# A change to a kernel

A Trainium2 kernel in Tile for eight cores. Each change is traced through the code before it is run; then its result is given, and at the end why.

## The inputs

From the reference program:

~~~python
D_MODEL = 1024
BATCH = 1
SEQ = 1024
DEPTH = 1
DEC_BATCH = 1
DEC_SEQ = 2048
PAST_LEN = 128
D_MIX = 2 * D_MODEL
D_FOURIER = D_MIX // 4
N_FGROUPS = 8
F_GROUP = D_FOURIER // N_FGROUPS
D_SSM = D_MIX - D_FOURIER
HEAD_DIM = 64
N_HEADS = D_SSM // HEAD_DIM
N_BC_GROUPS = 4
HEADS_PER_GROUP = N_HEADS // N_BC_GROUPS
D_STATE = 128
D_CONV = 5
CONV_PAD = D_CONV // 2
CONV_DIM = D_SSM + 2 * N_BC_GROUPS * D_STATE
CHUNK = 128
D_PLE = 256
D_IN_PROJ = 2 * D_FOURIER + D_SSM + CONV_DIM + 2 * N_HEADS
EPS = 1e-6
kernel_name = 'hybrid_fnet_ssd_bidir_encoder'
_drawn_inputs = setup_float32
def setup_float32(seed: int = 0) -> dict:
    key = jax.random.key(0)
    ks = jax.random.split(key, 20)
    nrm = jax.random.normal
    return {
        'x_prompt': nrm(ks[0], (BATCH, SEQ, D_MODEL), jnp.float32),
        'x_sample': nrm(ks[1], (DEC_BATCH, DEC_SEQ, D_MODEL), jnp.float32),
        'p_prompt': nrm(ks[2], (DEPTH, BATCH, SEQ, D_PLE), jnp.float32),
        'p_sample': nrm(ks[3], (DEPTH, DEC_BATCH, DEC_SEQ, D_PLE), jnp.float32),
        'norm_w': 1.0 + 0.02 * nrm(ks[4], (DEPTH, D_MODEL), jnp.float32),
        'w_in': nrm(ks[5], (DEPTH, D_MODEL, D_IN_PROJ), jnp.float32) * D_MODEL ** -0.5,
        'w_fmix': nrm(ks[6], (DEPTH, N_FGROUPS, F_GROUP, F_GROUP), jnp.float32) * F_GROUP ** -0.5,
        'conv_w': nrm(ks[7], (DEPTH, D_CONV, CONV_DIM), jnp.float32) * D_CONV ** -0.5,
        'conv_b': 0.02 * nrm(ks[8], (DEPTH, CONV_DIM), jnp.float32),
        'a_log_f': jnp.log(jax.random.uniform(ks[9], (DEPTH, N_HEADS), jnp.float32, 1.0, 16.0)),
        'a_log_b': jnp.log(jax.random.uniform(ks[10], (DEPTH, N_HEADS), jnp.float32, 1.0, 16.0)),
        'dt_bias_f': _dt_bias(ks[11]),
        'dt_bias_b': _dt_bias(ks[12]),
        'd_skip': 1.0 + 0.1 * nrm(ks[13], (DEPTH, N_HEADS), jnp.float32),
        'ssd_norm_w': 1.0 + 0.02 * nrm(ks[14], (DEPTH, D_SSM), jnp.float32),
        'w_out': nrm(ks[15], (DEPTH, D_MIX, D_MODEL), jnp.float32) * D_MIX ** -0.5,
        'w_ple_in': nrm(ks[16], (DEPTH, D_PLE, D_MODEL), jnp.float32) * D_PLE ** -0.5,
        'w_ple_gate': nrm(ks[17], (DEPTH, D_MODEL, D_MODEL), jnp.float32) * D_MODEL ** -0.5,
        'final_norm_w': 1.0 + 0.02 * nrm(ks[18], (D_MODEL,), jnp.float32),
    }
def setup_float32(seed=0):
    import zlib
    import numpy as np
    out = dict(_drawn_inputs(seed))
    spreads = {}
    factors = {'norm_w': 3.143,
     'conv_b': 9.105,
     'ssd_norm_w': 16.015,
     'final_norm_w': 8.399,
     'd_skip': 8.0}
    for name, (base, spread) in spreads.items():
        noise = np.random.default_rng([zlib.crc32(name.encode()), seed]).standard_normal(out[name].shape)
        drawn = base * np.exp(spread * noise) if base else spread * noise
        out[name] = __import__('jax').numpy.asarray(drawn.astype(out[name].dtype))
    for name, factor in factors.items():
        out[name] = (out[name] * factor).astype(out[name].dtype)
    return out
def setup_inputs():
    return {k: jnp.asarray(v).astype(jnp.bfloat16) for k, v in setup_float32(0).items()}
~~~

## The kernel

This version passes the check below. Parts that the changes do not touch are left out, as marked.

~~~python
import numpy as np
import ml_dtypes
import concourse.bass as bass
import concourse.tile as tile
from concourse import mybir
BF = mybir.dt.bfloat16
F32 = mybir.dt.float32
ACTF = mybir.ActivationFunctionType
ALU = mybir.AluOpType
PSUM = bass.MemoryType.PSUM
EPS = 1e-6
ALLC = [list(range(8))]
def input_shard_spec():
    return {}
def _consts(nc):
# ... lines 16 to 19 left out
    masks = nc.inline_tensor(m.astype(bf), name="c_masks")
# ... lines 21 to 33 left out
    return masks, dft, dftp, chan
def kernel(tc, ins, outs):
    nc = tc.nc
    V, S, G, T = nc.vector, nc.scalar, nc.gpsimd, nc.tensor
# ... lines 38 to 42 left out
    es = ExitStack()
    with es:
        const = es.enter_context(tc.sbuf_pool(name="const", bufs=1))
        ov = es.enter_context(tc.sbuf_pool(name="ov", bufs=1))
        work = es.enter_context(tc.sbuf_pool(name="work", bufs=2))
        psA = es.enter_context(tc.psum_pool(name="psA", bufs=2))
        psB = es.enter_context(tc.psum_pool(name="psB", bufs=2))
        psC = es.enter_context(tc.psum_pool(name="psC", bufs=2))
        psD = es.enter_context(tc.psum_pool(name="psD", bufs=2))
        KB = 1024
        W = ov.tile([128, 8, 774], BF, name="W", offset=56 * KB)
        win = ins["w_in"]
        xTs = {}
        def load_xT(o, b):
            xT = ov.tile([128, 8, 512], BF, name="xT", bufs=2, offset=69 * KB)
            nc.sync.dma_start_transpose(out=xT[:], in_=o.x[0, b * 512:(b + 1) * 512, :])
            xTs[o.q, b] = xT
        xtoks = {}
        def load_xtok(o, b, eng=None):
            for i in range(4):
                xt = xtoks[o.q, b, i] = const.tile([128, 1024], BF, name="xtok", bufs=4)
                (eng or nc.sync).dma_start(out=xt[:], in_=o.x[0, b * 512 + i * 128:b * 512 + (i + 1) * 128, :])
        def wseg(eng, o, n, src):
            eng.dma_start(out=W[:, :, o:o + n],
                          in_=win[0, :, bass.ds(src, n)].rearrange("(k p) n -> p k n", p=128))
        class Q:
            pass
        qs = []
        for q, (xn, pn, N, si) in enumerate(seqs):
            o = Q()
            o.x, o.p, o.N, o.nch, o.nb, o.q = ins[xn], ins[pn], N, N // 128, N // 512, q
            qs.append(o)
        P, M = qs
        normw = const.tile([128, 8], BF, name="normw")
        normwf = const.tile([128, 8], F32, name="normwf")
        masks = const.tile([128, 6, 128], BF, name="masks")
        U, LO, SUF, PRE, ID, ONE = [masks[:, i, :] for i in range(6)]
        nh = const.tile([128, 4], F32, name="nh")
        def wscale(lo, hi):
            for k in range(8):
                V.tensor_scalar(W[:, k, lo:hi], W[:, k, lo:hi], normwf[:, k:k + 1], None, ALU.mult)
        def load_start():
            load_xT(M, 0)
            nc.scalar.dma_start(out=normw[:], in_=ins["norm_w"][0, :].rearrange("(k p) -> p k", p=128),
                                allow_slow_non_contiguous=True)
            load_xtok(M, 0, nc.scalar)
            wseg(nc.scalar, 0, 128, 2560 + 192 * pid)
            nc.scalar.dma_start(out=masks[:], in_=c_masks[:])
            wseg(nc.sync, 128, 64, 2560 + 128 + 192 * pid)
            wseg(nc.sync, 192, 64, 512 + 64 * pid)
            wseg(nc.sync, 256, 128, 4096 + 128 * grp)
            wseg(nc.sync, 384, 128, 4608 + 128 * grp)
            wseg(nc.sync, 512, 192, 1024 + 192 * pid)
            wseg(nc.sync, 704, 64, 64 * pid)
            wseg(nc.sync, 768, 3, 5120 + 3 * pid)
            wseg(nc.sync, 771, 3, 5144 + 3 * pid)
            V.tensor_copy(normwf[:], normw[:])
            G.memset(nh[:], -0.5)
            wscale(0, 128)
            wscale(128, 256)
            wscale(256, 384)
            wscale(384, 512)
            wscale(512, 774)
        dtb = Aneg = dsk = cwT = cbr = diag = Gm = None
        def setup2():
            nonlocal dtb, Aneg, dsk, cwT, cbr, diag
            cwr = const.tile([5, 448], BF, name="cwr")
            cw = ins["conv_w"]
            cb = ins["conv_b"]
            csegs = [(0, 192, 192 * pid), (192, 128, 1536 + 128 * grp), (320, 128, 2048 + 128 * grp)]
            cbr = const.tile([1, 448], BF, name="cbr")
            for o, n, src in csegs:
                G.dma_start(out=cwr[:, o:o + n], in_=cw[0, :, bass.ds(src, n)])
                G.dma_start(out=cbr[:, o:o + n], in_=cb[0:1, bass.ds(src, n)])
            cwT = const.tile([128, 4, 6], F32, name="cwT")
            diag = const.tile([128, 4, 5, 128], BF, name="diag")
            for i, (o, n) in enumerate([(0, 128), (128, 64), (192, 128), (320, 128)]):
                pt = psB.tile([128, 2, 8], BF, tag="b", name="pt_cw")
                T.transpose(pt[0:n, 0, 0:5], cwr[:, o:o + n], masks[0:5, 4, 0:5])
                T.transpose(pt[0:n, 1, 0:1], cbr[:, o:o + n], masks[0:1, 4, 0:1])
# ... lines 123 to 129 stand in the diff
                            in_=ins[nm][0:1, bass.ds(3 * pid, 3)].partition_broadcast(128))
            dtb = const.tile([128, 6], F32, name="dtb")
            V.tensor_copy(dtb[:], hv[:, 0:6])
            Aneg = const.tile([128, 6], F32, name="Aneg")
            S.activation(Aneg[:], hv[:, 6:12], ACTF.Exp)
            V.tensor_scalar(Aneg[:], Aneg[:], -1.0, None, ALU.mult)
            dsk = const.tile([128, 3], F32, name="dsk")
            V.tensor_copy(dsk[:], hv[:, 12:15])
        def setup3():
            nonlocal Gm
            wf = const.tile([64, 64], BF, name="wf")
            G.dma_start(out=wf[:], in_=ins["w_fmix"][0, bass.ds(pid, 1), :, :].rearrange("o c d -> (o c) d"))
            chan = const.tile([64, 128], BF, name="chan")
            G.dma_start(out=chan[:], in_=c_chan[:])
            pg = psB.tile([128, 128], F32, tag="b", name="pg")
            T.matmul(pg[64:128, 0:64], chan[:, 0:64], wf[:], start=True, stop=True)
            T.matmul(pg[64:128, 64:128], chan[:, 64:128], wf[:], start=True, stop=True)
            Gm = const.tile([128, 2, 4, 256], BF, name="Gm")
            lay = [[(0, 1), (0, 1), (1, 1), (1, 1)], [(0, 1), (1, 1), (1, 1), (0, -1)],
                   [(0, 1), (0, -1), (1, 1), (1, -1)], [(0, 1), (1, -1), (1, 1), (0, 1)]]
            for q, N in enumerate((1024, 2048)):
                for c in range(4):
                    for i, (w, sg) in enumerate(lay[c]):
                        S.mul(Gm[64:128, q, c, 64 * i:64 * i + 64], pg[64:128, 64 * w:64 * w + 64],
                                        float(sg) / float(np.sqrt(N)))
        dft = ov.tile([128, 4, 4, 2, 512], BF, name="dft", offset=0)
        dftp = const.tile([128, 4, 2, 2, 256], BF, name="dftp")
        wple = const.tile([128, 2, 1024], BF, name="wple")
        ssw = const.tile([128, 16], BF, name="ssw")
        fnw = const.tile([128, 1024], BF, name="fnw")
        L = {}
        def load_dft():
            for c in range(4):
                nc.sync.dma_start(out=dft[:, c], in_=c_dft[:, c])
            nc.sync.dma_start(out=dftp[:], in_=c_dftp[:])
        def load_small():
            G.memset(ssw[:], 1.0)
            snv = ins["ssd_norm_w"][0, :].rearrange("(r f) -> f r", f=192)
            sswv = ssw[:].rearrange("p (r two) -> p r two", two=2)
            nc.sync.dma_start(out=sswv[:, :, 0], in_=snv[0:128, :], allow_slow_non_contiguous=True)
            nc.sync.dma_start(out=sswv[0:64, :, 1], in_=snv[128:192, :], allow_slow_non_contiguous=True)
            nc.sync.dma_start(out=wple[:], in_=ins["w_ple_in"][0].rearrange("(k p) n -> p k n", p=128))
            nc.sync.dma_start(out=fnw[:], in_=ins["final_norm_w"][:].unsqueeze(0).partition_broadcast(128))
        def load_wout():
            wout = L["wout"] = ov.tile([128, 16, 1024], BF, name="wout", offset=0)
            wo = ins["w_out"]
            for r in range(8):
                b = 512 + 192 * r
                nc.sync.dma_start(out=wout[:, 2 * r, :], in_=wo[0, b:b + 128, :])
                nc.sync.dma_start(out=wout[0:64, 2 * r + 1, :], in_=wo[0, b + 128:b + 192, :])
                nc.sync.dma_start(out=wout[64:128, 2 * r + 1, :], in_=wo[0, 64 * r:64 * r + 64, :])
        def load_wgate():
            wgate = L["wgate"] = ov.tile([128, 8, 1024], BF, name="wgate", offset=32 * KB)
            nc.sync.dma_start(out=wgate[:], in_=ins["w_ple_gate"][0].rearrange("(k p) n -> p k n", p=128))
        for o in qs:
            q, N = o.q, o.N
            off = 32 * KB
            def big(shape, dt, name, nbytes):
                nonlocal off
                if q == 0:
                    return const.tile(shape, dt, name=name)
                t = ov.tile(shape, dt, name=name, offset=off)
                off += nbytes
                return t
            o.C = big([128, N], BF, f"C{q}", 2 * N)
            o.u = big([128, N + 4], BF, f"u{q}", 2 * N + 64)
            o.sz = big([128, o.nch, 256], BF, f"sz{q}", 512 * o.nch)
            o.Sb = big([128, o.nch, 192], BF, f"Sb{q}", 384 * o.nch)
            V.memset(o.u[:, 0:2], 0.0)
            V.memset(o.u[:, N + 2:N + 4], 0.0)
            o.dt = const.tile([128, o.nch, 6], F32, name=f"dt{q}")
            o.a = const.tile([128, o.nch, 6], BF, name=f"a{q}")
            o.ey = const.tile([128, o.nch, 6], F32, name=f"ey{q}")
            o.dec = const.tile([128, o.nch, 6], F32, name=f"dec{q}")
# ... lines 204 to 232 stand in the diff
                S.copy(dst, src)
            pend.clear()
        def in_proj(o, b):
            rstd, rrow = o.rs[b]
            xT = xTs[o.q, b]
            pr = o.pr[b] = const.tile([128, 3, 516], BF, name="projr", bufs=3)
            if b == 0:
                V.memset(pr[:, :, 0:2], 0.0)
            else:
                G.tensor_copy(pr[:, :, 0:2], o.pr[b - 1][:, :, 512:514])
            if b == o.nb - 1:
                V.memset(pr[:, :, 514:516], 0.0)
            for t in range(4):
                pp = psA.tile([128, 512], F32, tag="a", name="pp")
                for k in range(8):
# ... lines 248 to 255 stand in the diff
                for k in range(8):
                    T.matmul(pp[:], xT[:, k, i * 128:(i + 1) * 128], W[:, k, 512:774], start=(k == 0), stop=(k == 7))
# ... lines 258 to 267 stand in the diff
                pc = psB.tile([128, 512], F32, tag="b", name="pc")
                for k in range(5):
                    T.matmul(pc[:], diag[:, 2 + t, k, :], pr[:, 1 + t, k:k + 512],
                             start=(k == 0), stop=(k == 4))
                if t == 0:
                    o.B[b] = work.tile([128, 512], BF, name="Bc")
                    dst = o.B[b][:]
# ... lines 275 to 280 stand in the diff
                pc = psB.tile([128, 192], F32, tag="b", name="pcx")
                T.matmul(pc[:], masks[0:1, 5, :], cbr[:, 0:192], start=True, stop=False, skip_group_check=True)
                for k in range(5):
                    T.matmul(pc[:, 0:128], pr[:, 0, i * 128 + k:i * 128 + k + 128], diag[:, 0, k, :],
                             start=False, stop=(k == 4), skip_group_check=True)
                for k in range(5):
# ... lines 287 to 293 stand in the diff
                hs = slice(3 * d, 3 * d + 3)
                T.matmul(pd[:, 0, :, hs], m_in, o.a[:, cs, hs], start=True, stop=True, skip_group_check=True)
                T.matmul(pd[:, 1, :, hs], m_ex, o.a[:, cs, hs], start=True, stop=True, skip_group_check=True)
            T.matmul(pd[:, 2], ONE, o.a[:, cs, :], start=True, stop=True, skip_group_check=True)
            S.activation(o.ey[:, cs, :], pd[:, 0], ACTF.Exp)
            S.activation(o.dec[:, cs, :], pd[:, 2], ACTF.Exp)
            wgt = work.tile([128, 4, 2, 6], BF, name="wgt")
            S.activation(wgt[:, :, 1, :], pd[:, 1], ACTF.Exp)
            V.tensor_tensor(wgt[:, :, 1, :], wgt[:, :, 1, :], o.dt[:, cs, :], ALU.mult)
            V.tensor_copy(wgt[:, :, 0, :], o.dt[:, cs, :])
            pb = psB.tile([128, 4, 128], BF, tag="b", name="pb")
            for i in range(4):
                c = b * 4 + i
                T.transpose(pb[:, i, :], o.B[b][:, i * 128:(i + 1) * 128], ID)
            Bt = work.tile([128, 4, 128], BF, name="Bt")
            S.copy(Bt[:], pb[:])
            pcb = psC.tile([128, 4, 128], F32, tag="c", name="pcb")
            for i in range(4):
                c = b * 4 + i
                T.matmul(pcb[:, i, :], o.B[b][:, i * 128:(i + 1) * 128], o.C[:, c * 128:(c + 1) * 128],
                         start=True, stop=True)
            cbm = work.tile([128, 4, 2, 128], BF, name="cbm")
            V.tensor_tensor(cbm[:], pcb[:].unsqueeze(2).to_broadcast([128, 4, 2, 128]),
                            masks[:, 0:2, :].unsqueeze(1).to_broadcast([128, 4, 2, 128]), ALU.mult)
# ... lines 318 to 333 stand in the diff
                V.tensor_tensor(GG[:], E[:].unsqueeze(1).to_broadcast([128, 2, 3, 128]),
                                cbm[:, i].unsqueeze(2).to_broadcast([128, 2, 3, 128]), ALU.mult)
                XX = work.tile([128, 2, 6, 64], BF, name="XX")
                xsv = o.xs[b][:, i, :].rearrange("p (h d) -> p h d", h=3)
                V.tensor_tensor(XX[:].rearrange("p v (d h) e -> p (v d) h e", d=2),
                                xsv.unsqueeze(1).to_broadcast([128, 4, 3, 64]),
                                wgt[:, i].rearrange("p v (d h) -> p (v d) h", d=2).unsqueeze(3).to_broadcast([128, 4, 3, 64]),
# ... lines 341 to 349 stand in the diff
                    for d in range(2):
                        T.matmul(py[:, 64 * h:64 * h + 64], GG[:, d, h, :], XX[:, 0, 3 * d + h, :],
                                 start=False, stop=(d == 1), skip_group_check=True)
                yd = o.ysend[:, c, 0:192]
                if c == 0:
# ... lines 355 to 362 stand in the diff
                if c < o.nch - 1:
                    for h in range(3):
                        hs = slice(64 * h, 64 * h + 64)
                        V.scalar_tensor_tensor(o.hf[:, hs], o.hf[:, hs], o.dec[:, c, h:h + 1], pS[:, hs],
                                               ALU.mult, ALU.add)
                    o.Hf = work.tile([128, 192], BF, name="Hf")
# ... lines 369 to 385 stand in the diff
            for c in range(4):
                for kh in range(nkt // 2):
                    pz = psB.tile([128, 2, 256], F32, tag="b", name="pz")
                    for kt in range(2):
                        s0 = 2 + c + 512 * (2 * kh + kt)
                        T.matmul(pz[:, kt], o.u[64:128, s0:s0 + 509:4], Gm[64:128, o.q, c, :], start=True, stop=True)
                    if (c + kh) % 2:
                        S.copy(Z[:, c, 2 * kh:2 * kh + 2, :], pz[:])
                    else:
                        V.tensor_copy(Z[:, c, 2 * kh:2 * kh + 2, :], pz[:])
        def fourierK(o):
            nkt = o.N // 512
            Z = o.Z
            tab = dft if nkt == 4 else dftp
            for j in range(nkt):
                pf = psB.tile([128, 256], F32, tag="b", name="pf")
                for half in range(2):
                    lst = [(c, kt, s) for c in ((0, 2), (1, 3))[half] for kt in range(nkt) for s in range(2)]
                    for n, (c, kt, s) in enumerate(lst):
                        k0 = 128 * j
                        T.matmul(pf[:, 128 * half:128 * half + 128],
                                 tab[:, c, kt, s, k0:k0 + 128],
                                 Z[:, c, kt, 128 * s:128 * s + 128],
# ... lines 409 to 418 stand in the diff
            if c == o.nch - 1:
                V.tensor_copy(o.hb[:], o.Sb[:, c, :])
            else:
                for h in range(3):
                    hs = slice(64 * h, 64 * h + 64)
                    V.scalar_tensor_tensor(o.hb[:, hs], o.hb[:, hs], o.dec[:, c, 3 + h:4 + h], o.Sb[:, c, hs],
# ... lines 425 to 430 stand in the diff
                hstep(o, hi - 1)
                hstep(o, hi - 2)
            for c in range(hi - 1, lo - 1, -1):
                ys = o.ysend[:, c, 0:192]
                hstep(o, c - 2)
                if c < o.nch - 1:
                    po = psD.tile([128, 3, 64], F32, tag="d", name="po")
                    T.matmul(po[:].rearrange("p h d -> p (h d)"), o.C[:, c * 128:(c + 1) * 128],
                             o.Hb.pop(c)[:], start=True, stop=True)
                    t = work.tile([128, 3, 64], BF, name="tb")
# ... lines 441 to 446 stand in the diff
                S.activation(sqs[:], o.ysend[:, c, 0:192], ACTF.Square,
                             accum_out=o.ysend[:, c, 256:258].bitcast(F32))
        def a2a(o, half, rnd):
            if rnd == 1:
                Y = work.tile([128, 8, 258], BF, name="Y", bufs=1)
            else:
                Y = ov.tile([128, 8, 258], BF, name="YA", offset=64 * KB)
            with tc.collective(replica_groups=ALLC, shared_outs=[Y[:]], sems=1) as cc:
                (recv,) = cc.sems
                inc = cc.remote_dma_broadcast_einops(Y[:].bitcast(mybir.dt.int32), o.ysend[:, 8 * half:8 * half + 8, :].bitcast(mybir.dt.int32), remote_sem=recv,
                                                     rearrange="R p S f -> S p R f")
                cc.wait_inc(recv, 16, acquire=[Y[:]])
            return Y
        def body(late, o, half, Y):
            wout, wgate = L["wout"], L["wgate"]
            xr = ov.tile([128, 1024], BF, name="xr", offset=83 * KB)
            row = (8 * half + pid) * 128
            nc.sync.dma_start(out=xr[:], in_=o.x[0, bass.ds(row, 128), :])
            pr = late.tile([128, 256], BF, name="pr", bufs=1)
            nc.sync.dma_start(out=pr[:], in_=o.p[0, 0, bass.ds(row, 128), :])
            sv = Y[:, :, 256:258].bitcast(F32).rearrange("p (g t) o -> p g (t o)", t=2)
            gs = late.tile([128, 4], F32, name="gs")
            V.tensor_tensor(gs[:], sv[:, :, 0], sv[:, :, 1], ALU.add)
            V.tensor_scalar(gs[:], gs[:], 1.0 / 384, EPS, ALU.mult, ALU.add)
# ... lines 471 to 476 stand in the diff
                for i in range(4):
                    kk = q4 * 4 + i
# ... lines 479 to 484 stand in the diff
                T.transpose(pt[:, i, :], pr[:, 128 * i:128 * i + 128], ID)
            S.copy(pT[:], pt[:])
            h = ov.tile([128, 1024], F32, name="h", offset=73 * KB)
            hb = ov.tile([128, 1024], BF, name="hbf", tag="hbf", offset=79 * KB)
            for n in range(2):
                ns = slice(512 * n, 512 * n + 512)
                ph = psA.tile([128, 512], F32, tag="a", name="ph")
                for k in range(16):
# ... lines 493 to 498 stand in the diff
                for i in range(4):
# ... lines 500 to 505 stand in the diff
                pg2 = psA.tile([128, 512], F32, tag="a", name="pg2")
                for k in range(8):
                    T.matmul(pg2[:], hT[:, k, :], wgate[:, k, ns], start=(k == 0), stop=(k == 7))
                gt = ov.tile([128, 512], F32, name="gt", offset=81 * KB)
                S.activation(gt[:], pg2[:], ACTF.Tanh, scale=0.5)
                pl = psC.tile([128, 512], F32, tag="c", name="pl")
                for k in range(2):
                    T.matmul(pl[:], pT[:, k, :], wple[:, k, ns], start=(k == 0), stop=(k == 1))
# ... lines 514 to 526 stand in the diff
                (recv,) = cc.sems
                cc.remote_dma_broadcast_einops(og_t[:], om[:], remote_sem=recv, repeat="R p f -> S p R f")
# ... lines 529 to 591 stand in the diff
~~~

## The check

Each version is built for the chip and then run in the instruction-level simulator with its race detector on. The run must end, and the outputs must be finite and agree with the reference within bounds. A version can fail by a data race, a semaphore race, a deadlock, NaN or inf, wrong values, a read of memory that it has not written, or a refusal by the build. The simulator fills memory that was never written with NaN and refuses most reads of bytes that still belong to an earlier tile. Tile gives a tile its slot at its first write; tiles of one tag take their slots in the order in which the code first writes them, while other ready work may be reordered; a deadlock over slots is found when the kernel is built.

## Change 1, to the kernel above

~~~diff
--- before.py
+++ after.py
@@ -123,7 +123,7 @@
                 V.tensor_copy(cwT[0:n, i, 0:5], pt[0:n, 0, 0:5])
                 V.tensor_copy(cwT[0:n, i, 5:6], pt[0:n, 1, 0:1])
                 for k in range(5):
-                    G.tensor_scalar(diag[0:n, i, k, 0:n], masks[0:n, 4, 0:n], cwT[0:n, i, k:k + 1], None, ALU.mult)
+                    V.tensor_scalar(diag[0:n, i, k, 0:n], masks[0:n, 4, 0:n], cwT[0:n, i, k:k + 1], None, ALU.mult)
             hv = const.tile([128, 15], BF, name="hv")
             for i, nm in enumerate(["dt_bias_f", "dt_bias_b", "a_log_f", "a_log_b", "d_skip"]):
                 G.dma_start(out=hv[:, 3 * i:3 * i + 3],
@@ -204,29 +204,34 @@
             o.hf = const.tile([128, 192], F32, name=f"hf{q}")
             o.hb = const.tile([128, 192], F32, name=f"hb{q}")
             o.ysend = const.tile([128, o.nch, 258], BF, name=f"ys{q}")
-            o.B, o.xs, o.pr, o.rs = {}, {}, {}, {}
+            o.B, o.xs, o.pr, o.rs, o.R = {}, {}, {}, {}, {}
         def sq1(o, b, i):
             if i == 0:
                 o.rs[b] = work.tile([128, 4], F32, name="ss", bufs=3)
             xt = xtoks.pop((o.q, b, i))
             S.activation(xt[:], xt[:], ACTF.Square, accum_out=o.rs[b][:, i:i + 1])
-        def rfin(o, b):
+        def rfin_a(o, b):
             ss = o.rs[b]
             rstd = work.tile([128, 4], F32, name="rstd", bufs=4)
             V.tensor_scalar(rstd[:], ss[:], 1.0 / 1024, EPS, ALU.mult, ALU.add)
             G.tensor_tensor(rstd[:], rstd[:], nh[:, 0:4], ALU.pow)
+            rb = work.tile([128, 4, 128], BF, name="rb", bufs=1)
+            for i in range(4):
+                V.tensor_scalar(rb[:, i, :], ONE, rstd[:, i:i + 1], None, ALU.mult)
+            o.rs[b] = (rstd, rb)
+        def rfin_b(o, b):
+            rstd, rb = o.rs[b]
             rp = psC.tile([128, 512], F32, tag="c", name="rp")
             for i in range(4):
-                rb = work.tile([128, 128], BF, name="rb")
-                V.tensor_scalar(rb[:], ONE, rstd[:, i:i + 1], None, ALU.mult)
-                T.matmul(rp[:, i * 128:(i + 1) * 128], rb[:], ID, start=True, stop=True)
-            rrow = const.tile([128, 512], F32, name="rrow", bufs=3)
+                T.matmul(rp[:, i * 128:(i + 1) * 128], rb[:, i, :], ID, start=True, stop=True)
+            rrow = const.tile([128, 512], F32, name="rrow", bufs=2)
             S.copy(rrow[:], rp[:])
             o.rs[b] = (rstd, rrow)
         def stats(o, b):
             for i in range(4):
                 sq1(o, b, i)
-            rfin(o, b)
+            rfin_a(o, b)
+            rfin_b(o, b)
         pend = []
         def flush():
             for dst, src in pend:
@@ -248,8 +253,9 @@
                     T.matmul(pp[:], W[:, k, t * 128:(t + 1) * 128], xT[:, k, :], start=(k == 0), stop=(k == 7))
                 dst = o.u[:, 2 + b * 512:2 + (b + 1) * 512] if t == 1 else pr[:, max(0, t - 1), 2:514]
                 V.tensor_tensor(dst, pp[:], rrow[:], ALU.mult)
-            if b > 0:
-                G.tensor_copy(o.pr[b - 1][:, :, 514:516], pr[:, :, 2:4])
+                if t == 3 and b > 0:
+                    G.tensor_copy(o.pr[b - 1][:, :, 514:516], pr[:, :, 2:4])
+                yield 1
             for i in range(4):
                 c = b * 4 + i
                 pp = psA.tile([128, 262], F32, tag="a", name="ppt")
@@ -258,10 +264,12 @@
                 S.activation(o.sz[:, c, :], pp[:, 0:256], ACTF.Silu, scale=rstd[:, i:i + 1])
                 flush()
                 V.scalar_tensor_tensor(o.dt[:, c, :], pp[:, 256:262], rstd[:, i:i + 1], dtb[:], ALU.mult, ALU.add)
+                yield 1
             cs = slice(b * 4, b * 4 + 4)
             S.activation(o.dt[:, cs, :], o.dt[:, cs, :], ACTF.Softplus)
             V.tensor_tensor(o.a[:, cs, :], o.dt[:, cs, :],
                             Aneg[:].unsqueeze(1).to_broadcast([128, 4, 6]), ALU.mult)
+            yield 1
         def conv(o, b):
             pr = o.pr[b]
             for t in range(2):
@@ -275,6 +283,7 @@
                 else:
                     dst = o.C[:, b * 512:(b + 1) * 512]
                 S.activation(dst, pc[:], ACTF.Silu, bias=cwT[:, 2 + t, 5:6])
+                yield 1
             o.xs[b] = work.tile([128, 4, 192], BF, name="xs")
             for i in range(4):
                 c = b * 4 + i
@@ -287,7 +296,13 @@
                     T.matmul(pc[:, 128:192], o.u[0:64, c * 128 + k:c * 128 + k + 128], diag[0:64, 1, k, 0:64],
                              start=False, stop=(k == 4), skip_group_check=True)
                 S.activation(o.xs[b][:, i, :], pc[:], ACTF.Silu)
-        def intra(o, b, nxt=None):
+                yield 1
+        def mkR(o, c):
+            R = o.R[c] = work.tile([128, 2, 3, 128], BF, name="R", bufs=3)
+            for d, m in enumerate((U, LO)):
+                G.tensor_tensor(R[:, d], m.unsqueeze(1).to_broadcast([128, 3, 128]),
+                                o.a[:, c, 3 * d:3 * d + 3].unsqueeze(2).to_broadcast([128, 3, 128]), ALU.mult)
+        def intra(o, b, nxt=None, fill=None):
             cs = slice(b * 4, b * 4 + 4)
             pd = psC.tile([128, 3, 4, 6], F32, tag="c", name="pd")
             for d, (m_in, m_ex) in enumerate([(U, SUF), (LO, PRE)]):
@@ -318,16 +333,13 @@
             Es = {}
             def expo(i):
                 c = b * 4 + i
-                R = work.tile([128, 2, 3, 128], BF, name="R")
-                for d, m in enumerate((U, LO)):
-                    G.tensor_tensor(R[:, d], m.unsqueeze(1).to_broadcast([128, 3, 128]),
-                                    o.a[:, c, 3 * d:3 * d + 3].unsqueeze(2).to_broadcast([128, 3, 128]), ALU.mult)
+                R = o.R.pop(c)
                 pse = psC.tile([128, 3, 128], F32, tag="c", name="pse")
                 T.matmul(pse[:], SUF, R[:, 0], start=True, stop=False)
                 T.matmul(pse[:], PRE, R[:, 1], start=False, stop=True)
                 E = Es[i] = work.tile([128, 3, 128], BF, name="E", bufs=3)
                 S.activation(E[:], pse[:], ACTF.Exp)
-            def chunk(i):
+            def chunk_a(i):
                 c = b * 4 + i
                 E = Es[i]
                 GG = work.tile([128, 2, 3, 128], BF, name="GG")
@@ -341,9 +353,15 @@
                                 ALU.mult)
                 xsD = work.tile([128, 3, 64], BF, name="xsD")
                 G.tensor_tensor(xsD[:], xsv, dsk[:].unsqueeze(2).to_broadcast([128, 3, 64]), ALU.mult)
+                return GG, XX, xsD
+            def chunk_b(i, GG, XX, xsD):
+                c = b * 4 + i
                 pS = psD.tile([128, 384], F32, tag="d", name="pS")
                 T.matmul(pS[:], Bt[:, i, :], XX[:, 1].rearrange("p h d -> p (h d)"), start=True, stop=True)
                 pend.append((o.Sb[:, c, :], pS[:, 192:384]))
+                if c > 0:
+                    po = psC.tile([128, 3, 64], F32, tag="c", name="pof")
+                    T.matmul(po[:].rearrange("p h d -> p (h d)"), o.C[:, c * 128:(c + 1) * 128], o.Hf[:], start=True, stop=True)
                 py = psD.tile([128, 192], F32, tag="d", name="py")
                 T.matmul(py[:], ID, xsD[:].rearrange("p h d -> p (h d)"), start=True, stop=False, skip_group_check=True)
                 for h in range(3):
@@ -355,8 +373,6 @@
                     V.memset(o.hf[:], 0.0)
                     S.copy(yd, py[:])
                 else:
-                    po = psC.tile([128, 3, 64], F32, tag="c", name="pof")
-                    T.matmul(po[:].rearrange("p h d -> p (h d)"), o.C[:, c * 128:(c + 1) * 128], o.Hf[:], start=True, stop=True)
                     t = work.tile([128, 3, 64], BF, name="tf")
                     V.tensor_tensor(t[:], po[:], o.ey[:, c, 0:3].unsqueeze(2).to_broadcast([128, 3, 64]), ALU.mult)
                     V.tensor_tensor(yd, py[:], t[:].rearrange("p h d -> p (h d)"), ALU.add)
@@ -369,17 +385,22 @@
                     V.tensor_copy(o.Hf[:], o.hf[:])
             expo(0)
             for i in range(4):
+                if b * 4 + i + 2 < o.nch:
+                    mkR(o, b * 4 + i + 2)
                 if i < 3:
                     expo(i + 1)
-                    flush()
-                chunk(i)
-                if nxt and i == 0:
-                    sq1(*nxt, 0)
-                    sq1(*nxt, 1)
-                if nxt and i in (1, 2):
-                    sq1(*nxt, i + 1)
-                if nxt and i == 2:
-                    rfin(*nxt)
+                flush()
+                t3 = chunk_a(i)
+                if fill:
+                    fill(i)
+                chunk_b(i, *t3)
+                if nxt and i < 2:
+                    sq1(*nxt, 2 * i)
+                    sq1(*nxt, 2 * i + 1)
+                if nxt and i == 1:
+                    rfin_a(*nxt)
+            if nxt:
+                rfin_b(*nxt)
         def fourierZ(o):
             nkt = o.N // 512
             Z = o.Z = const.tile([128, 4, nkt, 256], BF, name="Z", tag="Z")
@@ -409,10 +430,11 @@
                                  start=(n == 0), stop=(n == len(lst) - 1), skip_group_check=True)
                 ri = work.tile([128, 128], F32, name="ri")
                 S.copy(ri[:], pf[:, 128:256])
-                yy = work.tile([128, 4, 64], F32, name="yy")
+                yy = work.tile([128, 4, 64], F32, name="yy", bufs=1)
                 V.tensor_tensor(yy[:, 0:2].rearrange("p a b -> p (a b)"), pf[:, 0:128], ri[:], ALU.add)
                 V.tensor_tensor(yy[:, 2:4].rearrange("p a b -> p (a b)"), pf[:, 0:128], ri[:], ALU.subtract)
                 V.tensor_tensor(o.ysend[:, j::nkt, 192:256], yy[:], o.sz[:, j::nkt, 192:256], ALU.mult)
+                yield 1
         def hstep(o, c):
             if c <= 0:
                 return
@@ -425,6 +447,10 @@
                                            ALU.mult, ALU.add)
             o.Hb[c - 1] = work.tile([128, 192], BF, name="Hb", bufs=4)
             G.tensor_copy(o.Hb[c - 1][:], o.hb[:])
+        def run(g, n=1000):
+            for _ in range(n):
+                if next(g, None) is None:
+                    break
         def outputs(o, hi, lo):
             if hi == o.nch:
                 o.Hb = {}
@@ -441,6 +467,7 @@
                     V.tensor_tensor(t[:], po[:], o.ey[:, c, 3:6].unsqueeze(2).to_broadcast([128, 3, 64]), ALU.mult)
                     V.tensor_tensor(ys, ys, t[:].rearrange("p h d -> p (h d)"), ALU.add)
                 G.tensor_tensor(ys, ys, o.sz[:, c, 0:192], ALU.mult)
+                yield 1
         def sumsq(o, half):
             for c in range(8 * half, 8 * half + 8):
                 sqs = work.tile([128, 192], BF, name="sqs")
@@ -471,6 +498,7 @@
             G.tensor_tensor(gs[:], gs[:], nh[:, 0:4], ALU.pow)
             for r in range(8):
                 V.tensor_scalar(Y[:, r, 0:192], Y[:, r, 0:192], gs[:, r // 2:r // 2 + 1], None, ALU.mult)
+            yield 1
             YT = ov.tile([128, 16, 128], BF, name="YT", offset=69 * KB)
             for q4 in range(4):
                 pt = psB.tile([128, 4, 128], BF, tag="b", name="ptY")
@@ -479,6 +507,8 @@
                     T.transpose(pt[:, i, :], Y[:, kk // 2, 128 * (kk % 2):128 * (kk % 2) + 128], ID)
                 V.tensor_tensor(YT[:, q4 * 4:q4 * 4 + 4, :], pt[:],
                                 ssw[:, q4 * 4:q4 * 4 + 4].unsqueeze(2).to_broadcast([128, 4, 128]), ALU.mult)
+                if q4 % 2:
+                    yield 1
             pT = late.tile([128, 2, 128], BF, name="pT", bufs=1)
             pt = psB.tile([128, 2, 128], BF, tag="b", name="ptP")
             for i in range(2):
@@ -493,6 +523,7 @@
                     T.matmul(ph[:], YT[:, k, :], wout[:, k, ns], start=(k == 0), stop=(k == 15))
                 V.tensor_tensor(h[:, ns], ph[:], xr[:, ns], ALU.add)
                 S.copy(hb[:, ns], h[:, ns])
+                yield 1
             hT = ov.tile([128, 8, 128], BF, name="hT", offset=77 * KB)
             for q4 in range(2):
                 pt = psB.tile([128, 4, 128], BF, tag="b", name="ptH")
@@ -500,6 +531,7 @@
                     kk = q4 * 4 + i
                     T.transpose(pt[:, i, :], hb[:, 128 * kk:128 * kk + 128], ID)
                 S.copy(hT[:, q4 * 4:q4 * 4 + 4, :], pt[:])
+            yield 1
             s2 = late.tile([128, 2], F32, name="s2")
             for n in range(2):
                 ns = slice(512 * n, 512 * n + 512)
@@ -514,13 +546,14 @@
                 V.scalar_tensor_tensor(gt[:], gt[:], 1.0, pl[:], ALU.add, ALU.mult)
                 V.scalar_tensor_tensor(h[:, ns], gt[:], 0.5, h[:, ns], ALU.mult, ALU.add)
                 S.activation(gt[:], h[:, ns], ACTF.Square, accum_out=s2[:, n:n + 1])
+                yield 1
             rs = late.tile([128, 1], F32, name="rs")
             V.tensor_tensor(rs[:], s2[:, 0:1], s2[:, 1:2], ALU.add)
             V.tensor_scalar(rs[:], rs[:], 1.0 / 1024, EPS, ALU.mult, ALU.add)
             G.tensor_tensor(rs[:], rs[:], nh[:, 0:1], ALU.pow)
             om = ov.tile([128, 1024], BF, name="hbf", tag="hbf", offset=79 * KB)
             V.scalar_tensor_tensor(om[:], h[:], rs[:, 0:1], fnw[:], ALU.mult, ALU.mult)
-            return om
+            bcast(o, half, om)
         def bcast(o, half, om):
             og_t = ov.tile([128, 8, 1024], BF, name="og", offset=48 * KB)
             with tc.collective(replica_groups=ALLC, shared_outs=[og_t[:]], sems=1) as cc:
@@ -529,63 +562,99 @@
                 cc.wait_inc(recv, 16, acquire=[og_t[:]])
             ovw = outs[o.q][0, 1024 * half:1024 * half + 1024, :].rearrange("(r p) f -> p r f", p=128)
             nc.sync.dma_start(out=ovw, in_=og_t[:])
+        def mix(*gens):
+            tot = max(n for _, n in gens)
+            done = [0] * len(gens)
+            for k in range(1, tot + 1):
+                for x, (g, n) in enumerate(gens):
+                    want = (k * n + tot - 1) // tot
+                    run(g, want - done[x])
+                    done[x] = want
+            for g, n in gens:
+                run(g)
         late = work
-        with tc.manual_schedule(engines={mybir.EngineType.Activation, mybir.EngineType.SP}):
+        with tc.manual_schedule(engines={mybir.EngineType.Activation, mybir.EngineType.SP, mybir.EngineType.PE,
+                                         mybir.EngineType.Pool}):
             load_start()
             stats(M, 0)
             load_xT(M, 1)
             load_xtok(M, 1)
+            ip = in_proj(M, 0)
+            run(ip, 4)
             setup2()
-            stats(M, 1)
-            in_proj(M, 0)
+            for i in range(4):
+                sq1(M, 1, i)
+            rfin_a(M, 1)
+            run(ip)
+            rfin_b(M, 1)
             load_xT(M, 2)
             load_xtok(M, 2)
-            stats(M, 2)
+            ip = in_proj(M, 1)
+            run(ip, 4)
+            for i in range(4):
+                sq1(M, 2, i)
+            rfin_a(M, 2)
             load_xtok(M, 3)
             load_dft()
-            in_proj(M, 1)
+            mkR(M, 0)
+            mkR(M, 1)
+            run(ip)
             load_xT(M, 3)
-            conv(M, 0)
-            intra(M, 0, (M, 3))
+            rfin_b(M, 2)
+            run(conv(M, 0))
+            ip = in_proj(M, 2)
+            intra(M, 0, (M, 3), lambda i: run(ip, 1))
             load_xtok(P, 0)
             load_small()
-            in_proj(M, 2)
+            run(ip)
             load_xT(P, 0)
-            conv(M, 1)
-            intra(M, 1, (P, 0))
+            run(conv(M, 1))
+            ip = in_proj(M, 3)
+            intra(M, 1, (P, 0), lambda i: run(ip, 1))
+            load_xtok(P, 1)
+            run(ip)
+            load_xT(P, 1)
             setup3()
-            load_xtok(P, 1)
-            in_proj(M, 3)
-            load_xT(P, 1)
-            conv(M, 2)
-            intra(M, 2, (P, 1))
-            in_proj(P, 0)
-            conv(M, 3)
+            run(conv(M, 2))
+            ip = in_proj(P, 0)
+            intra(M, 2, (P, 1), lambda i: run(ip, 1))
+            run(ip)
             fourierZ(M)
-            intra(M, 3)
-            fourierK(M)
+            run(conv(M, 3))
+            ip = in_proj(P, 1)
+            intra(M, 3, None, lambda i: run(ip, 1))
+            flush()
+            mkR(P, 0)
+            mkR(P, 1)
+            fk = fourierK(M)
+            mix((outputs(M, 16, 12), 4), (fk, 4))
             load_wout()
-            in_proj(P, 1)
-            outputs(M, 16, 8)
-            conv(P, 0)
+            mix((outputs(M, 12, 8), 4), (ip, 5))
+            mix((outputs(M, 8, 4), 4), (conv(P, 0), 6))
             sumsq(M, 1)
             Y0 = a2a(M, 1, 0)
-            outputs(M, 8, 0)
+            fourierZ(P)
+            mix((outputs(M, 4, 0), 4), (conv(P, 1), 6))
             load_wgate()
-            conv(P, 1)
-            fourierZ(P)
             sumsq(M, 0)
             Y1 = a2a(M, 0, 1)
-            intra(P, 0)
-            om = body(late, M, 1, Y0)
-            bcast(M, 1, om)
-            intra(P, 1)
+            g0 = body(late, M, 1, Y0)
+            intra(P, 0, None, lambda i: run(g0, 1 if i else 0))
+            run(g0, 2)
+            intra(P, 1, None, lambda i: run(g0, 1))
             flush()
-            fourierK(P)
-        outputs(P, 8, 0)
-        sumsq(P, 0)
-        om = body(late, M, 0, Y1)
-        bcast(M, 0, om)
-        Y2 = a2a(P, 0, 2)
-        om = body(late, P, 0, Y2)
-        bcast(P, 0, om)
+            run(g0)
+            g1 = body(late, M, 0, Y1)
+            fk = fourierK(P)
+            ob = outputs(P, 8, 0)
+            run(ob, 1)
+            run(fk, 1)
+            run(ob, 1)
+            run(fk)
+            for _ in range(6):
+                run(ob, 1)
+                run(g1, 1)
+            sumsq(P, 0)
+            Y2 = a2a(P, 0, 2)
+            run(g1)
+            run(body(late, P, 0, Y2))
~~~

### Trace

1. Hunks in order.
   - `diag` writes go from `G` to `V`.
   - `rfin` splits: `rfin_a` fills `rb` [128,4,128] (bufs=1), `rfin_b` writes `rp` (tag "c") and `rrow` (bufs 3 to 2).
   - `in_proj` and `conv` yield; the `o.pr[b - 1]` edge copy moves to `t == 3`.
   - `mkR` builds `R` early (bufs=3, `o.R`).
   - `chunk` splits; `pof` (tag "c") moves before `py`; `flush()` runs every trip.
   - `fourierK`, `outputs` and `body` yield; `yy` bufs=1; `body` ends in `bcast`.
   - `run` and `mix` are new; PE and Pool join the manual order, which now covers the tail; the main sequence is rewritten.

2. `diag` on VectorE. The operands are bf16 `masks`, an fp32 [P,1] pointer scalar `cwT`, and bf16 output in SBUF. All start at partition 0, and the pointer scalar may have its own dtype by the Trainium skill's VectorE page. Legal.

3. Is `rb` with one slot overwritten too early, or does PE block on it? Order: `rfin_a(M,0)`, `rfin_b(M,0)`, `rfin_a(M,1)`, `rfin_b(M,1)`, `rfin_a(M,2)`, `rfin_b(M,2)`, then inside each `intra` an a at `i == 1` and a b after the loop. Every a follows the previous b in code, so the slot's last readers are already queued on PE. `o.rs[b]` holds `ss`, then `(rstd, rb)`, then `(rstd, rrow)`. A generator unpacks `rstd, rrow = o.rs[b]` at its first `next`: for in_proj(M,2) that is `fill(0)` of intra(M,0), after `rfin_b(M, 2)`; for (M,3) it follows the b ending intra(M,0); for (P,1) the one ending intra(M,2). The right pair is found each time.

4. `rrow` has two slots. Allocations are M0, M1, M2, M3, P0, P1. M2 takes M0's slot after `run(ip)` of M0. M3 is written at the end of intra(M,0) in M1's slot, and M1's projections ended earlier. P0 takes M2's after in_proj(M,2) ended; P1 takes M3's after in_proj(M,3) ended. No writer waits on something later in PE or ACT order.

5. Does `in_proj` meet undefined `dtb`? `run(ip, 4)` stops at the yield after `t == 3`; `dtb` is first used in the following loop and `Aneg` after that loop, both after `setup2()` assigned the enclosing names. Python reads the closure cell at use, so the values exist.

6. The moved edge copy reads `pr[:, :, 2:4]`, rows 0, 1, 2, written at t=0, 2, 3. At `t == 3` all three exist. conv(M,0) follows in_proj(M,1), conv(M,1) follows `run(ip)` of M2, conv(M,2) follows M3, and conv(M,3) needs only the memset edge. conv(P,0) comes after `mix(..., (ip, 5))`, which drains the remaining 4+1 pieces of P1. `projr` has three slots: M3 starts in intra(M,1), after conv(M,0); P0 in intra(M,2), after conv(M,1); P1 in intra(M,3), after conv(M,2). Their readers precede them.

7. `mkR`: who wrote `o.a`? `mkR(M,0)` and `mkR(M,1)` follow the end of in_proj(M,0). In intra(M,0), i=2 makes chunk 4, from in_proj(M,1), drained. In intra(M,1), i=2 makes chunk 8, from M2, drained by `run(ip)`. intra(M,2) i=3 makes 13, from M3, drained. In intra(M,3) i=2 gives 16, refused by `< o.nch`. P chunks 4 and 5 come from P1. Slots: at i=0 R0, R1 and R2 are live; at i=1 R3 takes R0's slot, whose matmul was queued by `expo(0)`. `expo` pops exactly the key made, and `mkR(P, 0)` comes when no M tile remains.

8. Tag "d", two slots, in PE order: pS0, py0, pS1, py1. pS1 needs pS0 copied out by `S.copy`; `flush()` now precedes each `chunk_b` in ACT order, at i=3 too. After chunk 3 the next flush comes from the second loop of `in_proj`, the explicit ones after intra(M,3) and intra(P,1), or i=0 of intra(P,1); each precedes the next "d" tile. Thus PE cannot block with its copy behind it on ACT.

9. Tag "c": pd, pcb, pse0, pse1, (pl in a fill), pof, pse2. pof1 needs a slot freed by the Exp of an earlier pse, queued on ACT before the fill, or by the `tf` product on V. When pl falls in a fill, its release is V's `gt` update, which needs only pl and the Tanh already issued. pof reads `o.Hf` of chunk c-1, written on V at the end of the prior `chunk_b`; c=0 skips it. No cycle forms.

10. Loads on SP. `load_xT(M,2)` waits for M0, drained; (M,3) for M1; (P,0) for M2; (P,1) for M3, each behind the matching `run(ip)`. `xtok` has four slots: load_xtok(M,2) follows the `sq1(M,1)` calls, (P,0) follows intra(M,0) which squares (M,3), and (P,1) follows intra(M,1).

11. Overlaid `ov` memory. M's tiles run from 32768: 4096+4160+8192+6144 ends at 55360. `wout` (0 to 32 KiB) follows all four `fk` pieces that read `dft`; fourierK(P) takes `dftp`. `wgate` (32 to 48 KiB) covers C1, u1 and part of sz1; `load_wgate` follows outputs(M,4,0), their last reader. `YA` at 64 KiB covers W, drained in the mix before the exchange. `og` at 48 KiB covers Sb1 and W, also finished. YT, h, hT, gt and xr lie on dead xT slots.

12. Piece counts in `body`: 1+2+2+1+2 = 8 yields. g0 gets 0+1+1+1, then 2, then four calls: the ninth runs the tail and `bcast` inside intra(P,1) at i=3, between a and b. The tail needs nothing from `chunk_b`. g1 gets six pieces, so its `om` and `og` come after a2a(P,0,2); the collective order changes, but equally on all cores. YA of round 2 follows the readers of Y0. g1 reads Y1, from `work`. `hbf`, `xr` and `pr` of each body follow the earlier body's readers.

13. Are output pieces lost? outputs(P,8,0) has 8 yields: 1+1+6. fourierK(P) is drained by `run(fk)`. `mix` drains every generator. `sumsq(M,1)` follows outputs down to 8 and all of fk, so columns 192:256 are filled. `Hb` splits at 12, 8 and 4 carry on through `o.Hb`; with lookahead two, at most three of four slots are live.

14. fourierZ(M) follows in_proj(M,3) and `setup3`, so `u` and `Gm` are written. Z of P, one slot, follows fourierK(M). Space per partition: R +1536, rb +512, rrow -2048, yy -1024, so the total falls by 1024 bytes.

15. Left-out lines hide where the collective's waits run; the printed order gives no core a different sequence. The riskiest access is PE's fixed order over tags "c" and "d" with fills between, closed by `flush()` before every `chunk_b` and by Exp standing ahead of the fill on ACT. No fault was found; the forecast is a pass, with the remaining risk in slot deadlock under the wider manual order.

Verdict before the run: it passes the check (chance of passing: 80 in 100).

### Result

The version passed the check.

## Why change 1 passed

A near version deadlocked:

~~~text
concourse.bass_interp.DeadlockException: Deadlock detected!
Tile R_1068 (needed by I-1069, InstTensorTensor from kernel.py::303) is waiting for a slot of tag 'R' (without tag= or offset=, a tile's tag is its name) of pool 'work' (bufs=3); all of that tag's slots are held by R_1018, R_764, R_809.
Tile py_833 (needed by I-834, InstMatmult from kernel.py::366) is waiting for a slot of tag 'd' of pool 'psD' (bufs=2); all of that tag's slots are held by pS_789, pS_829.
Tile xT_917 (needed by I-918, InstDmaTransposeAnt from kernel.py::58) is waiting for a slot of tag 'offset=70656 bytes=8192 bufs=2 align_bytes=32' of pool 'ov' (bufs=2); all of that tag's slots are held by xT_424, xT_555.
[cut]
~~~

From that version to this one:

~~~diff
--- before.py
+++ after.py
@@ -124,5 +124,5 @@
                 V.tensor_copy(cwT[0:n, i, 5:6], pt[0:n, 1, 0:1])
                 for k in range(5):
-                    G.tensor_scalar(diag[0:n, i, k, 0:n], masks[0:n, 4, 0:n], cwT[0:n, i, k:k + 1], None, ALU.mult)
+                    V.tensor_scalar(diag[0:n, i, k, 0:n], masks[0:n, 4, 0:n], cwT[0:n, i, k:k + 1], None, ALU.mult)
             hv = const.tile([128, 15], BF, name="hv")
             for i, nm in enumerate(["dt_bias_f", "dt_bias_b", "a_log_f", "a_log_b", "d_skip"]):
@@ -390,5 +390,5 @@
                 if i < 3:
                     expo(i + 1)
-                    flush()
+                flush()
                 t3 = chunk_a(i)
                 if fill:
@@ -574,5 +574,6 @@
                 run(g)
         late = work
-        with tc.manual_schedule(engines={mybir.EngineType.Activation, mybir.EngineType.SP, mybir.EngineType.PE}):
+        with tc.manual_schedule(engines={mybir.EngineType.Activation, mybir.EngineType.SP, mybir.EngineType.PE,
+                                         mybir.EngineType.Pool}):
             load_start()
             stats(M, 0)
~~~

The weakest place is PSUM tag `"d"`, two slots, under a manual order that now includes PE. Each `chunk_b` takes a `pS` and a `py`, and a `pS` stays held at least until the deferred `S.copy` in `flush()` has read it (VectorE's `o.hf` update reads it too). The line that holds is `flush()`, now outside `if i < 3:`, so it runs before all four `chunk_b` calls.

In the near version the last trip skipped it. Order on the tag: pS of chunk 2, py of chunk 2, pS of chunk 3, py of chunk 3. The last waits while both `pS` tiles stay held, as the message says: `py_833`, held by `pS_789, pS_829`. PE stops there. Likely in `intra(M, 0, ...)`: ACT reaches `S.copy(rrow[:], rp[:])`, whose `rp` matmuls sit behind `py` on PE, while the pending copies wait for the later `flush()` in `in_proj`. The cycle is closed; the `R` and `xT` waits follow from the stopped PE.

The original kernel also flushed only under `i < 3`. PE was absent from its `manual_schedule`, so the `in_proj` matmuls leading to the next `flush()` could likely run before that `py`.

The deciding rule comes from code and message: a slot's releasing instruction must not stand, in a fixed order, behind work that needs the slot. The near version with this hunk alone: not run.

On a chip. No chip run of this version is shown, and a pass in the simulator leaves that open.

The trace in hindsight. Step 8 decided it, rightly naming `flush()` at i=3.

False steps:
- 3: "inside each `intra`". Only the three calls given `nxt` run `rfin_a` and `rfin_b`; `intra(M, 3, None, ...)` and both P calls get none.
- 8: "pS1 needs pS0 copied out". The message shows `pS_829` placed while `pS_789` was held; the following `py` waits.
- 11: "their last reader". `outputs` never reads `u1`; its last printed reader in code order is `conv(M, 3)`.
- 13: "at most three of four slots are live". `hstep(o, c - 2)` creates `Hb[c - 3]` before `pop(c)`, so at c = 14 keys 14, 13, 12, 11 are live: four, which still fit.
- 15: "Left-out lines hide where the collective's waits run". Both `cc.wait_inc` lines are printed.

The pass settles the slot-deadlock doubt for this build and the simulator only.

To carry over. When PE joins a manual order, check for each PSUM tag, the last loop trip included, that every deferred copy that frees a slot is issued before ACT work that depends on PE instructions behind the tile needing that slot.
